# A change to a kernel

A Trainium2 kernel in Tile. Each change is traced through the code before it is run; then its result is given, and at the end why.

## The inputs

From the reference program:

~~~python
D_MODEL = 1024
BATCH = 1
SEQ = 1024
DEPTH = 1
CHUNK = 64
Q_BLOCK = 128
EPS = 1e-6
ATTN_HEADS = 16
HEAD_DIM = 64
Q_RANK = 256
KV_RANK = 128
IDX_HEADS = 16
IDX_DIM = 64
TOPK_MAX = 256
NUM_BUCKETS = 32
MAX_DISTANCE = 128
D_INNER = 2 * D_MODEL
SSD_HEADDIM = 64
SSD_HEADS = D_INNER // SSD_HEADDIM
SSD_GROUPS = 8
D_STATE = 128
CONV_W = 4
CONV_DIM = D_INNER + 2 * SSD_GROUPS * D_STATE
D_FF = -(-8 * D_MODEL // (3 * 256)) * 256
IN_SIZES = [Q_RANK, KV_RANK, IDX_DIM, IDX_HEADS, D_INNER, CONV_DIM, SSD_HEADS, D_MODEL, D_MODEL]
IN_COLS = int(sum(IN_SIZES))
IN_SPLITS = [int(v) for v in np.cumsum(IN_SIZES)[:-1]]
kernel_name = "hybrid_dsa_ssd_gated_block"
~~~

The reference program's inputs, by name, type and shape:

~~~text
x: float32 [1, 1024, 1024]
c: float32 [1, 1024]
positions: int32 [1, 1024]
ada_w: float32 [1024, 6144]
ada_b: float32 [6144]
pre_norm_mix: float32 [1024]
post_norm_mix: float32 [1024]
pre_norm_ffn: float32 [1024]
post_norm_ffn: float32 [1024]
w_in: float32 [1024, 8688]
q_norm: float32 [256]
kv_norm: float32 [128]
w_uq: float32 [256, 2048]
w_uv: float32 [16, 128, 64]
rel_bias: float32 [32, 16]
w_qidx: float32 [256, 1024]
kidx_norm: float32 [64]
conv_w: float32 [4, 4096]
conv_b: float32 [4096]
dt_bias: float32 [32]
a_log: float32 [32]
d_skip: float32 [32]
ssd_norm: float32 [2048]
w_o_attn: float32 [1024, 1024]
w_o_ssd: float32 [2048, 1024]
w_out: float32 [1024, 1024]
w_ffn_in: float32 [1024, 5632]
w_ffn_out: float32 [2816, 1024]
~~~

## The kernel

This version passes the check below. Parts that the changes do not touch are left out, as marked.

~~~python
import math
from contextlib import ExitStack, contextmanager
from itertools import zip_longest
import numpy as np
import concourse.bass as bass
import concourse.tile as tile
from concourse import mybir
F32 = mybir.dt.float32
F32R = mybir.dt.float32r
BF = mybir.dt.bfloat16
AF = mybir.ActivationFunctionType
OP = mybir.AluOpType
AX = mybir.AxisListType
P = 128
D = 1024
L = 1024
KT = D // P
NT = L // P
EPS = 1e-6
Q_RANK, KV_RANK, HEADS, HD = 256, 128, 16, 64
TOPK = 256
D_INNER, SSD_HEADS, GROUPS = 2048, 32, 8
D_FF = 2816
FT = D_FF // P
NEG = -1e30
BIGGEST = float(np.finfo(np.float32).max)
LOWEST = -BIGGEST
# ... lines 28 to 34 stand in the diff
EARLY = 20
KEPT = 2
POA_BOTH = 5
AT_IN_Q = 4
WARM = 8
Y_IN_Q = range(8, 12)
SK = 8
COLS = {}
_n = 0
for _name, _w in (("ada_b", 48), ("pre_mix", 8), ("post_mix", 8), ("pre_ffn", 8), ("post_ffn", 8),
                  ("q_norm", 2), ("kv_norm", 1), ("kidx_norm", 1), ("conv_b", 32), ("cw0", 32),
                  ("cw1", 32), ("cw2", 32), ("cw3", 32), ("ssd_norm", 16), ("c", 8)):
    COLS[_name] = (_n, _w)
    _n += _w
NVEC = _n
TC = dict(schedule_with_timeline_sim=True)
class Arena:
    def __init__(self, ctx, tc, tag, slots, cols):
        self.pool = ctx.enter_context(tc.tile_pool(name="arena" + tag, bufs=slots))
        self.slots, self.tag, self.cols = slots, tag, cols
    def __call__(self, name, shape=None, dt=F32):
        return self.pool.tile(list(shape or (P, self.cols)), dt, name=name, tag=self.tag, bufs=self.slots)
def build(tc, a, dbg=None, stop=99, slots=None):
    nc = tc.nc
    V, S, G, T, SP = nc.vector, nc.scalar, nc.gpsimd, nc.tensor, nc.sync
    ctx = ExitStack()
    n_slots = dict(H=32, Q=26, R=8, EV=9, raw=4, hi=3, lo=3)
    n_slots.update(slots or {})
    con = ctx.enter_context(tc.tile_pool(name="con", bufs=1))
    sm = ctx.enter_context(tc.tile_pool(name="sm", bufs=2))
    wp = ctx.enter_context(tc.tile_pool(name="wp", bufs=2))
    vp = ctx.enter_context(tc.tile_pool(name="vp", bufs=1))
    H_ = Arena(ctx, tc, "H", n_slots["H"], 512)
    Q = Arena(ctx, tc, "Q", n_slots["Q"], 512)
    R = Arena(ctx, tc, "R", n_slots["R"], 1024)
    EV = Arena(ctx, tc, "EV", n_slots["EV"], 512)
    pd = ctx.enter_context(tc.tile_pool(name="pd", bufs=3, space=bass.MemoryType.PSUM))
    ps = ctx.enter_context(tc.tile_pool(name="ps", bufs=5, space=bass.MemoryType.PSUM))
    dr = ctx.enter_context(tc.tile_pool(name="dr", bufs=1, space=bass.MemoryType.DRAM))
    def bank_d(name):
        return pd.tile([P, 512], F32, name=name, tag="d", bufs=3)
    def bank(name):
        return ps.tile([P, 512], F32, name=name, tag="s", bufs=5)
    def f(x):
        return x.bitcast(F32)
    def half(b):
        return slice(512 * b, 512 * b + 512)
    BS = (0, 1)
    ALL = slice(0, 512)
    P3 = ((0, 0), (0, 1), (1, 0))
    def dump(key, ap, idx=None):
        if dbg is not None and key in dbg:
            d = dbg[key] if idx is None else dbg[key][idx]
            SP.dma_start(d, ap)
    ends = {}
    @contextmanager
    def in_order(*engines, behind=False):
        traced = nc.cur_bb.bb.instructions
        n = len(traced)
        last = traced[-1]
        yield
        n = next(k for k in reversed(range(len(traced))) if traced[k] is last) + 1
        prev = dict(ends) if behind else {}
        for i in traced[n:]:
            if i.engine in engines:
                if i.engine in prev:
                    tc.add_manual_dep(i, prev[i.engine], mybir.DependencyInfo(
                        mybir.DependencyClass.NoSync, mybir.DependencyReason.DATA), reason="in_order")
                prev[i.engine] = i.name
        ends.update(prev)
    barrier = {}
    def behind(ins):
        i = ins.ins
        if i.engine in barrier:
            tc.add_manual_dep(i, barrier[i.engine], mybir.DependencyInfo(
                mybir.DependencyClass.NoSync, mybir.DependencyReason.DATA), reason="behind")
        return i.name
    class Stream:
        def __init__(self, tag, width, raw_bufs, hi_bufs, lo_bufs, ahead):
            self.q, self.used, self.tiles, self.ahead = [], 0, [], ahead
# ... lines 115 to 123 left out
        def load(self):
            src, kt = self.q[len(self.tiles)]
# ... lines 126 to 129 left out
            self.lo = behind(self.eng[len(self.tiles) % len(self.eng)].tensor_tensor(lo[:, :kt], raw[:, :kt], f(hi[:, :kt]), op=OP.subtract))
            self.tiles.append((hi, lo))
        def next(self):
            self.used += 1
            while len(self.tiles) < min(self.used - 1 + self.ahead, len(self.q)):
                self.load()
            return self.tiles[self.used - 1]
    W = Stream("w", 4, n_slots["raw"], n_slots["hi"], n_slots["lo"], n_slots["hi"] - 1)
    def small_weights(src, after=None):
# ... lines 139 to 154 left out
        o, _ = COLS[name]
# ... lines 156 to 205 left out
    def wpieces(ks, n=4):
        return [(W.next(), 0, ks[i:i + n]) for i in range(0, len(ks), n)]
# ... lines 208 to 259 left out
        return con.tile([P, 1024], F32, name="steady", tag="steady")
# ... lines 261 to 265 left out
    def ada_slow(j):
        at = col("ada_b", j)
        for h in range(2):
            t = wp.tile([P, 4, P], F32, name="adaw", tag="adaw", bufs=2).rearrange("p k m -> p (k m)")
# ... lines 270 to 272 left out
            last = next(i for i in reversed(nc.cur_bb.bb.instructions) if i.engine == mybir.EngineType.DVE)
# ... lines 274 to 280 left out
    def x_load(b, after):
        for k in range(KT):
# ... lines 283 to 286 left out
            after = nc.cur_bb.bb.instructions[-1].name
# ... lines 288 to 441 left out
        for _ in range(8):
# ... lines 443 to 447 left out
        t = vp.tile([P, NT, P], F32R, name="vt", bufs=1).rearrange("p (i k) n -> p i (k n)", i=2)
        yield t[:, 0], t[:, 1]
        for _ in range(5):
            yield Q("th", dt=F32R), Q("tl", dt=F32R)
    XC = {n: [] for n in ("1", "2", "3", "4")}
    for n, k0, b in (("11", 0, 0), ("21", 4, 0), ("22", 4, 1)):
        XC[n] = [(Hs[k0 + j][0][b], Hs[k0 + j][1][b]) for j in range(4)]
    dm1 = con.tile([P, 4], F32, name="dm1")
    V.tensor_tensor(dm1, mod[:, 4:8], mod[:, 0:4], op=OP.subtract)
    RAWS = [("w0", n_slots["raw"])] * 4 + [("uraw", 1), ("uh", 1), ("ul", 1)] + [("adaw", 2)] * 2
    raw_n = [0]
    def raw_tile(name):
        tag, bufs = RAWS[raw_n[0] % len(RAWS)]
        raw_n[0] += 1
        return wp.tile([P, 4, P], F32, name=name, tag=tag, bufs=bufs)
    def raw_load(name, ch, h):
        r = raw_tile(name)
        behind(SP.dma_start(r, a["w_in"][ch][:, 4 * h:4 * h + 4]))
        return r
    def pair_parts(src):
        hi = wp.tile([P, 4, P], F32R, name="phi", tag="w1", bufs=n_slots["hi"])
        lo = wp.tile([P, 4, P], F32R, name="plo", tag="w2", bufs=n_slots["lo"])
        behind(S.activation(hi, src, AF.Copy))
        behind(G.tensor_tensor(lo, src, f(hi), op=OP.subtract))
        return hi, lo
    def pair_product(p, w, x, start):
        for i in range(4):
            for k, (wi, xi) in enumerate(P3):
                T.matmul(p, w[wi][:, i], XC[x][i][xi], start=start and i == 0 and k == 0, stop=i == 3 and k == 2,
                         skip_group_check=True)
    def gate_pair(c0, d0, c1, d1):
        def store(t, dst, src=None):
            S.activation(t, t if src is None else src, AF.Silu)
            SP.dma_start(dst, t)
        a11, a12, w11 = ahead_w or (raw_load("a11", c0, 0), raw_load("a12", c0, 1), None)
        ahead_w.clear()
        a21, a22 = raw_load("a21", c1, 0), raw_load("a22", c1, 1)
        p, g0 = bank("p0"), EV("cg")
        pair_product(p, w11 or pair_parts(a11), "11", True)
        S.activation(g0, p, AF.Copy)
        yield
        s1, s2 = raw_tile("s1"), raw_tile("s2")
        G.tensor_tensor(s1, a21, a22, op=OP.add)
        G.tensor_tensor(s2, s1, a11, op=OP.subtract)
        p2 = bank_d("p2")
        pair_product(p2, pair_parts(a12), "21", True)
        V.tensor_tensor(g0, p2, g0, op=OP.add)
        store(g0, d0[:, half(0)])
        yield
        g1 = EV("cg")
        pair_product(p, pair_parts(s2), "2", False)
        S.activation(g1, p, AF.Copy)
        yield
        p5, u1 = bank("p5"), EV("cu")
        pair_product(p5, pair_parts(s1), "1", True)
        S.activation(u1, p5, AF.Copy)
        G.tensor_tensor(a21, a11, a21, op=OP.subtract)
        yield
        pair_product(p, pair_parts(a21), "3", False)
        V.tensor_tensor(u1, p, u1, op=OP.add)
        store(u1, d1[:, half(1)])
        G.tensor_tensor(a12, a12, s2, op=OP.subtract)
        yield
        pair_product(p5, pair_parts(a12), "22", False)
        V.tensor_tensor(g1, p5, g1, op=OP.add)
        store(g1, d0[:, half(1)])
        yield
        pair_product(p, pair_parts(a22), "4", False)
        store(EV("cu"), d1[:, half(0)], p)
        yield
    tiles = [(1 + t, d_z[t]) for t in range(2 * PAIRS)]
    ahead_w = [raw_load("a11", tiles[0][0], 0), raw_load("a12", tiles[0][0], 1)]
    ahead_w.append(pair_parts(ahead_w[0]))
    homes = t_homes()
    for j in range(4):
        x11, x12, x21, x22 = X0[j][0], X0[j][1], X0[4 + j][0], X0[4 + j][1]
        m4 = mod[:, 4 + j:5 + j]
        n_ins = len(nc.cur_bb.bb.instructions)
        V.tensor_tensor(x11, x12, x11, op=OP.subtract)
        V.scalar_tensor_tensor(x12, x22, dm1[:, j:j + 1], x12, op0=OP.add, op1=OP.subtract)
        V.scalar_tensor_tensor(x22, x22, m4, x11, op0=OP.add, op1=OP.subtract)
        V.scalar_tensor_tensor(x21, x21, m4, x22, op0=OP.add, op1=OP.subtract)
        for n, x in (("2", x22), ("1", x11), ("3", x12), ("4", x21)):
# ... lines 531 to 537 stand in the diff
    def wide(c, other=bank_d):
        W.plan(col_tile(a["w_in"][c]))
        p = [(other if b else bank_d)("pw") for b in BS]
        dense([(p[b], b, ALL) for b in BS], wpieces(ks8), Hs)
        return p
    def conv(ch, dst, other=bank_d):
        p = wide(17 + ch, other)
        ts = [EV("cv") for b in BS]
        for b in BS:
            S.activation(ts[b], p[b], AF.Identity, bias=col("conv_b", ch), scale=col("cw3", ch))
        for s, nm_ in ((1, "cw2"), (2, "cw1"), (3, "cw0")):
            w = col(nm_, ch)
            V.scalar_tensor_tensor(ts[0][:, s:], p[0][:, :512 - s], w, ts[0][:, s:], op0=OP.mult, op1=OP.add)
            V.scalar_tensor_tensor(ts[1][:, :s], p[0][:, 512 - s:], w, ts[1][:, :s], op0=OP.mult, op1=OP.add)
            V.scalar_tensor_tensor(ts[1][:, s:], p[1][:, :512 - s], w, ts[1][:, s:], op0=OP.mult, op1=OP.add)
        return [(ts[b], dst[:, half(b)]) for b in BS]
    def conv_out(outs):
        for t, dst in outs:
            S.activation(t, t, AF.Silu)
            SP.dma_start(dst, t)
    kept = steady()
    widx = kept[:, 896:1024].rearrange("p (t h) -> p t h", t=NT)
    xd = kept[:, 512:768].rearrange("p (t h) -> p t h", t=NT)
    def latents():
        rs = {}
        def squares(t, b, rows=P):
            sq = EV("sq")
            S.activation(sq[0:rows], lat[t][b][0:rows], AF.Square)
            return sq
        yield
        yield
        yield
        sums = [[squares(t, b) for t in range(2)] for b in BS]
        for b in BS:
            V.tensor_tensor(sums[b][0], sums[b][0], sums[b][1], op=OP.add)
        yield
        yield
        for b in BS:
            rs[b] = rstd([sums[b][0]], Q_RANK)
        yield
        yield
        for b in BS:
            pr = rspread(rs[b])
            for t in range(2):
                raw = lat[t][b]
                V.scalar_tensor_tensor(raw, raw, col("q_norm", t), pr, op0=OP.mult, op1=OP.mult)
                QN[t][0][b], QN[t][1][b] = split(Q, raw, "qn", lo_eng=G)
                dump("qn", raw, (t, slice(None), half(b)))
            yield
        sums = [squares(3, b, 64) for b in BS]
        yield
        yield
        for b in BS:
            rs[b] = rstd([sums[b]], 64, rows=64)
        sums = [squares(2, b) for b in BS]
        yield
        yield
        for b in BS:
            rs[2 + b] = rstd([sums[b]], KV_RANK)
            pr = rspread(rs[b])
            kn = EV("kn")
            V.scalar_tensor_tensor(kn[0:64], misc[b][0:64], col("kidx_norm")[0:64], pr[0:64], op0=OP.mult, op1=OP.mult)
            hi, lo = Q("ksh", dt=F32R), Q("ksl", dt=F32R)
            for o in (0, 64):
                S.activation(hi[o:o + 64], kn[0:64], AF.Copy)
                V.tensor_tensor(lo[o:o + 64], kn[0:64], f(hi[0:64]), op=OP.subtract)
            KS[0][b], KS[1][b] = hi, lo
            dump("kn", kn[0:64], (slice(None), half(b)))
            yield
        for b in BS:
            pt = bank("pmt")
            for t in range(4):
                T.transpose(pt[:, t * P:(t + 1) * P], misc[b][:, t * P:(t + 1) * P], ident)
            pt3 = pt.rearrange("p (t c) -> p t c", t=4)
            V.tensor_scalar(widx[:, 4 * b:4 * b + 4], pt3[:, :, 96:112], 1.0 / 32.0, None, op0=OP.mult)
            V.tensor_tensor(xd[:, 4 * b:4 * b + 4], pt3[:, :, 64:96], dtb[:, None, :].to_broadcast([P, 4, 32]), op=OP.add)
            yield
            kv, pr = lat[2][b], rspread(rs[2 + b])
            V.scalar_tensor_tensor(kv, kv, col("kv_norm"), pr, op0=OP.mult, op1=OP.mult)
            yield
# ... lines 618 to 627 stand in the diff
                kept[:, 512:768].rearrange("p (t h) -> p t h", t=NT), kept[:, 768:896].rearrange("p (c h) -> p c h", c=NCH))
    dt, acum, decay, cdec = consts(kept)
    def tied(ins, last):
        tc.add_manual_dep(ins.ins, last[ins.ins.engine], mybir.DependencyInfo(
            mybir.DependencyClass.NoSync, mybir.DependencyReason.DATA), reason="behind")
    def dt_part():
        tmp = [wp.tile([P, 4, P], F32, name="dt_tmp", tag="adaw", bufs=2).rearrange("p (i t) (u h) -> p i (t u) h", i=2, h=32)
               for _ in range(2)]
        e, q, pl, dA = (x[:, i] for x in tmp for i in range(2))
        last = {}
        for i in nc.cur_bb.bb.instructions:
            last[i.engine] = i.name
        S.activation(e, xd, AF.Abs)
        i = S.activation(e, e, AF.Exp, scale=-1.0).ins.name
        nA = con.tile([P, 32], F32, name="nA")
        tc.add_manual_dep(S.activation(nA, alb, AF.Exp).ins, i, mybir.DependencyInfo(
            mybir.DependencyClass.NoSync, mybir.DependencyReason.DATA), reason="behind")
        tied(V.tensor_scalar(q, e, 2.0, None, op0=OP.add), last)
        V.reciprocal(q, q)
        V.tensor_tensor(q, e, q, op=OP.mult)
        V.tensor_tensor(e, q, q, op=OP.mult)
        V.tensor_scalar(pl, e, 1.0 / 17.0, None, op0=OP.mult)
        for m in (15, 13, 11, 9, 7, 5, 3):
            V.scalar_tensor_tensor(pl, pl, 1.0 / m, e, op0=OP.add, op1=OP.mult)
        V.scalar_tensor_tensor(pl, pl, 1.0, q, op0=OP.add, op1=OP.mult)
        V.tensor_scalar(pl, pl, 2.0, None, op0=OP.mult)
        V.scalar_tensor_tensor(dt, xd, 0.0, pl, op0=OP.max, op1=OP.add)
        V.scalar_tensor_tensor(dA, dt, -1.0, nA[:, None, :].to_broadcast([P, NT, 32]), op0=OP.mult, op1=OP.mult)
        yield
        pc = bank("pcum")
        pcv = pc[:, 0:256].rearrange("p (c t h) -> p c t h", c=NCH, t=2)
        dAv = dA.rearrange("p (c t) h -> p c t h", t=2)
        T.matmul(pc[:, 0:256], tri, dA.rearrange("p t h -> p (t h)"), start=True, stop=False)
        T.matmul(pcv[:, :, 1, :], ones, dAv[:, :, 0, :], start=False, stop=True)
        ptot = bank("ptot")
        T.matmul(ptot[:, 0:128], ones, dAv[:, :, 0, :], start=True, stop=False)
        T.matmul(ptot[:, 0:128], ones, dAv[:, :, 1, :], start=False, stop=True)
        V.tensor_copy(acum.rearrange("p t h -> p (t h)"), pc[:, 0:256])
        tot = e[:, 0:NCH, :]
        V.tensor_copy(tot.rearrange("p c h -> p (c h)"), ptot[:, 0:128])
        V.tensor_tensor(decay.rearrange("p (c t) h -> p c t h", t=2), tot[:, :, None, :].to_broadcast([P, NCH, 2, 32]),
                        acum.rearrange("p (c t) h -> p c t h", t=2), op=OP.subtract)
        S.activation(decay, decay, AF.Exp)
        S.activation(cdec, tot, AF.Exp)
        yield
        for b in BS:
            pa = bank("pacT")
            for t in range(4):
                T.transpose(pa[0:32, t * P:(t + 1) * P], acum[:, 4 * b + t, :], ident)
            for dst, fn in ((d_ac, AF.Copy), (d_ea, AF.Exp)):
                t = EV("acT")[0:32]
                S.activation(t, pa[0:32], fn)
                S.dma_start(dst[2 * b:2 * b + 2].rearrange("c h l -> h c l"), t.rearrange("h (c l) -> h c l", c=2))
        dump("dt", dt)
        dump("acum", acum)
        S.dma_start(d_kept, kept[:, 0:896])
    if stop <= 1:
        ctx.close()
        return
    QT0 = 2
    acc = {i: (Q if i < 4 else R)(f"acc{i}") for i in range(QT0, NT)}
    wq = [None]
    def index_queries(c):
        if c % 2 == 0:
            wq[0] = small_weights(a["w_qidx"][c // 2])
        pq = [bank("pqi") for b in BS]
        dense([(pq[0][:, 256:512], 0, slice(256, 512)), (pq[1], 1, ALL)], [(wq[0], 2 * (c % 2), [0, 1])], QN)
        qss = []
        for hh in range(2):
            o, oo = 64 * hh, 64 - 64 * hh
            qs = []
            for b in BS:
                t = Q("qs", dt=F32R)
                cl = slice(256, 512) if b == 0 else ALL
                pv = pq[b][o:o + 64, cl]
                S.activation(t[o:o + 64, cl], pv, AF.Copy)
                V.tensor_tensor(t[oo:oo + 64, cl], pv, f(t[o:o + 64, cl]), op=OP.subtract)
                qs.append(t)
            qss.append(qs)
        return qss
# ... lines 708 to 731 left out
    class Ranked:
        def __init__(self, tiles, eng):
            self.tiles, self.eng = tiles, eng
            self.n = [(i + 1) * P for i in tiles]
            for name in ("c", "ce", "cand", "cnt", "kk", "ks", "sg", "tm"):
                setattr(self, name, sm.tile([P, len(tiles)], F32, name=name + "_", tag=name + eng, bufs=1))
# ... lines 738 to 740 left out
        def rows(self):
            return [(x, acc[i][:, 0:self.n[x]]) for x, i in enumerate(self.tiles)]
        def count(self, op, at, eng):
            for x, y in self.rows():
                a_ = at if isinstance(at, float) else at[:, x:x + 1]
                o, jk = self.cnt[:, x:x + 1], self.junk[:, 0:self.n[x]]
                if eng == "v" or (eng == "sv" and x):
                    if eng == "sv":
                        jk = self.late[:, 0:self.n[x]]
                    V.tensor_scalar(jk, y, a_, 0.0, op0=op, op1=OP.add, accum_out=o)
                else:
                    S.activation(jk, y, AF.Sign, scale=-1.0, bias=a_, accum_out=o)
        def take(self, eng):
            self.count(OP.is_ge, self.cand, eng)
            E, tm = self.small, self.tm
            by_sign = {"v": 0, "sv": 1, "s": len(self.tiles)}[eng]
            if by_sign < len(self.tiles):
# ... lines 758 to 762 left out
        def start(self):
            for (x, y), i in zip(self.rows(), self.tiles):
                V.memset(y[0:64, self.n[x] - 64:self.n[x]], LOWEST)
                dump("iscore", y, (i, slice(None), slice(0, self.n[x])))
            self.count(OP.is_ge, 0.0, "v")
# ... lines 768 to 798 left out
        def mark(self):
            for x, y in self.rows():
                V.tensor_scalar(y, y, self.c[:, x:x + 1], self.sg[:, x:x + 1], op0=OP.subtract, op1=OP.mult)
            self.count(OP.is_gt, 0.0, "v")
            V.tensor_scalar(self.tm, self.cnt, -1.0, float(TOPK), op0=OP.mult, op1=OP.add)
            for x, d in self.rows():
# ... lines 805 to 809 left out
                V.tensor_scalar(MK[self.tiles[x]], run, 1.0, -NEG, op0=OP.subtract, op1=OP.mult)
# ... lines 811 to 847 left out
    for _ in zip_longest(*(g.bits() for g in groups)):
# ... lines 849 to 963 left out
    def weave(x, nx, y, ny, z=iter(()), nz=0, lead=1):
        i = j = k = 0
        while i < nx or j < ny:
            if j >= ny or (i < nx and i * ny <= j * nx * lead):
                next(x, None)
                i += 1
            else:
                next(y, None)
                j += 1
            while k < nz and k * (nx + ny) < nz * (i + j):
                next(z, None)
# ... lines 975 to 984 left out
    def attention(steps, beside, fill, nf):
        ahead = biases(*steps[0])
        for n, s_ in enumerate(steps + [None]):
# ... lines 988 to 991 left out
                    vt = vp.tile([P, NT, P], F32, name="vt", bufs=1)
                    SP.dma_start(vt, d_v[hp])
                    att["w"] = small_weights(a["w_uq"][hp], rows[1]), vt
                uq, vt = att["w"]
                PR = {}
                nms, ahead = ahead, biases(*steps[n + 1]) if n + 1 < len(steps) else None
                nxt = att_scores(u, uq, nms, PR)
            prev = att.get("prev")
            out, turns = (att_out(*prev), 2 * prev[1] + 2) if prev else (iter(()), 0)
            order = [nxt]
            for i in range(4):
                order += [out] * (-(-(i + 1) * turns // 4) - order.count(out)) + [nxt]
            order.append(out)
            k = 0
            for i, g in enumerate(order):
                next(g, None)
                if n and i in (2, 5, 8):
                    next(slow, None)
                while k < nf[n] and k * len(order) < nf[n] * (i + 1):
                    next(fill, None)
                    k += 1
            if s_ is not None:
                att["prev"] = (hp, u, vt, PR)
            beside()
    rows, turn_ = [], [0]
    slow = (x for j in range(16, 48) for x in ada_slow(j))
    def ada_next():
        turn_[0] += 1
        if turn_[0] > 4:
            next(sums, None)
    def gate(c, dst, fn, scale=1.0, other=bank):
        p = wide(c, other)
        for b in BS:
            t = EV("g")
            S.activation(t, p[b], fn, scale=scale)
            SP.dma_start(dst[:, half(b)], t)
    KH = FT // 2
    d_t = dr.tile([4, 4, P, KH, P], F32, name="d_t")
    units = iter([(c, k0) for c in range(4) for k0 in (0, 4, 8)])
    sum_bufs = [wp.tile([P, 4, P], F32, name="adaw", tag="adaw", bufs=2) for _ in range(2)]
    both = vp.tile([P, NT, P], F32, name="vt", bufs=1)
    sum_bufs += [both[:, 0:4], both[:, 4:8]]
    def weight_sums(c, k0):
        n = min(4, KH - k0)
        b11, b12, b21, b22 = (x[:, 0:n] for x in sum_bufs)
        for x, t, o in ((b11, c, 0), (b12, 4 + c, 0), (b22, 4 + c, KH), (b21, c, KH)):
            tc.add_manual_dep(SP.dma_start(x, a["w_ffn_out"][t][:, o + k0:o + k0 + n]).ins, W.issue, mybir.DependencyInfo(
                mybir.DependencyClass.NoSync, mybir.DependencyReason.DATA), reason="behind")
        G.tensor_tensor(b11, b12, b11, op=OP.subtract)
        G.tensor_tensor(b12, b22, b12, op=OP.subtract)
        G.tensor_tensor(b22, b22, b11, op=OP.subtract)
        G.tensor_tensor(b21, b22, b21, op=OP.subtract)
        for i, x in enumerate((b11, b22, b12, b21)):
            SP.dma_start(d_t[i, c][:, k0:k0 + n], x)
    def ssd_sums():
        for c in range(4):
            for k0 in (0, 4):
                x, y, z = (EV("wsum", (P, 4, P)) for _ in range(3))
                def load(d, t, o):
                    tc.add_manual_dep(SP.dma_start(d, a["w_o_ssd"][t][:, o + k0:o + k0 + 4]).ins, ada_after[0], mybir.DependencyInfo(
                        mybir.DependencyClass.NoSync, mybir.DependencyReason.DATA), reason="behind")
                def store(i, d):
                    SP.dma_start(d_s[i, c][:, k0:k0 + 4], d)
                load(x, c, 0)
                load(y, 4 + c, 0)
                load(z, 4 + c, SK)
                yield
                G.tensor_tensor(x, y, x, op=OP.subtract)
                store(0, x)
                yield
                G.tensor_tensor(y, z, y, op=OP.subtract)
                store(2, y)
                yield
                G.tensor_tensor(z, x, z, op=OP.subtract)
                store(1, z)
                load(x, c, SK)
                yield
                G.tensor_tensor(x, x, z, op=OP.add)
                store(3, x)
    sums = ssd_sums()
    def conv_tile(t):
        conv_out(conv(*t))
        conv_n[0] += 1
        if conv_n[0] > FILL.count("x") - 12:
            weight_sums(*next(units))
    pend, conv_n = [], [0]
    def conv_steps(ch, dst):
        W.plan(col_tile(a["w_in"][17 + ch]))
        w = wpieces(ks8)
        ends = sm.tile([P, 3], F32, name="ends")
        def tap(t, p, b, s, nm_):
            c = col(nm_, ch)
            V.scalar_tensor_tensor(t[:, s:], p[:, :512 - s], c, t[:, s:], op0=OP.mult, op1=OP.add)
            if b:
                V.scalar_tensor_tensor(t[:, :s], ends[:, 3 - s:], c, t[:, :s], op0=OP.mult, op1=OP.add)
        def first(t, p, b):
            S.activation(t, p, AF.Identity, bias=col("conv_b", ch), scale=col("cw3", ch))
            if b == 0:
                V.tensor_copy(ends, p[:, 509:512])
            tap(t, p, b, 1, "cw2")
        def others(t, p, b):
            tap(t, p, b, 2, "cw1")
            tap(t, p, b, 3, "cw0")
        def end(t, p, b):
            th = EV("th")
            S.activation(th, t, AF.Tanh)
            V.scalar_tensor_tensor(t, th, 1.0, t, op0=OP.add, op1=OP.mult)
            SP.dma_start(dst[:, half(b)], t)
        for b in BS:
            p, t = bank_d("pw"), EV("cv")
            for _ in dense_steps(p, b, w, Hs):
                if pend:
                    pend.pop(0)()
                yield
            pend.extend(lambda f_=f_, t=t, p=p, b=b: f_(t, p, b) for f_ in (first, others, end))
            pend.pop(0)()
            yield
    def gate_steps(c, dst):
        W.plan(col_tile(a["w_in"][c]))
        w = wpieces(ks8)
        for b in BS:
            p = bank_d("pw")
            yield from dense_steps(p, b, w, Hs)
            t = EV("g")
            S.activation(t, p, AF.Tanh, scale=0.5)
            SP.dma_start(dst[:, half(b)], t)
            yield
    def woven():
        for kind in WOVEN:
            if kind == "a":
                t = next(n_a)
                yield from gate_steps(49 + t, d_sga[t])
            else:
                tiles = group_tiles(next(n_x))
                for t in tiles:
                    yield from conv_steps(*t)
    n_x, n_z, n_a = iter(range(5, GROUPS)), iter(range(2 * PAIRS, 16)), iter(range(8))
    for kind in FILL:
        if kind == "x":
            conv_tile(next(convs))
        elif kind == "z":
            t = next(n_z)
            if t in (8, 10, 12):
                if t == 8:
                    dts = dt_part()
                next(dts, None)
            gate(1 + t, d_z[t], AF.Silu)
            if t == 9:
                ada_after = [W.issue]
            if t == 12:
                rows.append(ada_rows())
        else:
            t = next(n_a)
            gate(49 + t, d_sga[t], AF.Tanh, 0.5)
    rows.append(W.issue)
    halved = col("conv_b", 0, 5 * 32)
    V.tensor_scalar(halved, halved, 0.5, None, op0=OP.mult)
    units = [(hp, u) for hp in range(8) for u in U_ORDER]
    fill = woven()
    with in_order(mybir.EngineType.PE):
        attention(units, ada_next, fill, [2, 2, 4, 4] * 8 + [0])
        for _ in fill:
            pass
        while pend:
            pend.pop(0)()
    for _ in range(39):
        ada_next()
    for _ in slow:
# ... lines 1160 to 1227 left out
            zy = vp.tile([P, NT, P], F32, name="vt", bufs=1).rearrange("p k m -> p (k m)") if (4 * g + c) % 3 == 0 else R("zy")
# ... lines 1229 to 1309 left out
    def beside():
# ... lines 1311 to 1354 left out
        def two_tiles(src, ts):
            W.plan(col_tile(src[ts[0]]) + col_tile(src[ts[1]])[:1])
            return [wpieces(ks8), [(W.next(), 0, ks8[:4]), (small_weights(src[ts[1]][:, 4:8]), 0, ks8[4:])]]
# ... lines 1358 to 1388 left out
    with in_order(mybir.EngineType.PE):
        prev = done = None
        for n, s_ in enumerate([(c, g) for g in range(GROUPS) for c in range(NCH)] + [None]):
# ... lines 1392 to 1394 left out
            for _ in range(0 if s_ else 4):
                next(filler, None)
            for i, g in enumerate(steps):
                next(g)
                if i == 0 and done:
                    squares(*done)
                while k < nf and (i >= (0, 3, 5)[k] if nf == 3 else k * len(steps) < nf * (i + 1)):
                    next(filler, None)
# ... lines 1403 to 1405 left out
        for _ in filler:
# ... lines 1407 to 1423 left out
    after = {}
# ... lines 1425 to 1442 left out
        after[i1.engine], after[i2.engine] = i1.name, i2.name
# ... lines 1444 to 1548 left out
    first_w = W.next()
# ... lines 1550 to 1553 left out
    vts = vp.tile([P, NT, P], F32, name="vt", bufs=1).rearrange("p (i k) n -> p i (k n)", i=2)
# ... lines 1555 to 1610 left out
    def ssd_step(x, nxt):
        i, c = x
        ahead_of(x)
        for (_, work), got in zip(tasks[x], loaded[x]):
# ... lines 1615 to 1617 left out
        w = [first_w if x == (1, 0) else W.next(), W.next()]
# ... lines 1619 to 1654 left out
    with in_order(mybir.EngineType.PE):
        norm = [ry(0), ry(1)]
        W.eng[:] = [V]
        extra = con.tile([P, 2, 4, P], F32R, name="steady", tag="steady")
        W.spare = extra[:, 0], extra[:, 1]
        W.ahead, W.n = W.ahead + 1, 0
        for n, x in enumerate(SEQ):
            ssd_step(x, (SEQ + SEQ1)[n + 1])
            if n in (3, 5, 7, 10):
                next(norm[n >= 7])
        out = []
        for t, _ in enumerate(mixed(0, MG[0], out)):
# ... lines 1667 to 1669 left out
        for n, x in enumerate(SEQ1):
            ssd_step(x, (SEQ1 + [None])[n + 1])
            next(rest)
        out = []
        for t, _ in enumerate(mixed(1, MG[1], out)):
            for _ in range((1, 1, 0, 1, 1, 0, 0, 0)[t]):
                next(rest)
# ... lines 1677 to 1679 left out
        return wp.tile([P, 4, P], F32, name=name, tag="w" + str(part), bufs=(n_slots["raw"], n_slots["hi"], n_slots["lo"])[part])
# ... lines 1681 to 1703 left out
    held, lower_n, sum_n, ahead = {}, [0], [0], [None]
    def sum_tile(name):
        tag, bufs = SUMS[sum_n[0] % 5]
        sum_n[0] += 1
        return wp.tile([P, 4, P], F32, name=name, tag=tag, bufs=bufs)
# ... lines 1709 to 1724 left out
                both = vp.tile([P, NT, P], F32, name="vt", bufs=1)
# ... lines 1726 to 1797 left out
    with in_order(mybir.EngineType.PE, behind=True):
        fill, rest = early(range(EARLY)), residual_steps(1, *out, y1)
        for n in (2, 1, 12, 4):
            for _ in range(n):
                next(fill)
            next(rest)
        next(rest, None)
        ffn_sums(x1, y1)
        parts_eng[0] = G
        for _ in fill:
# ... lines 1808 to 1811 left out
    vts = vp.tile([P, NT, P], F32, name="vt", bufs=1).rearrange("p (i k) n -> p i (k n)", i=2)
# ... lines 1813 to 2063 left out
~~~

## The check

Each version is built for the chip and then run in the instruction-level simulator with its race detector on. The run must end, and the outputs must be finite and agree with the reference within bounds. A version can fail by a data race, a semaphore race, a deadlock, NaN or inf, wrong values, a read of memory that it has not written, or a refusal by the build. The simulator fills memory that was never written with NaN and refuses most reads of bytes that still belong to an earlier tile. Tile gives a tile its slot at its first write; tiles of one tag take their slots in the order in which the code first writes them, while other ready work may be reordered; a deadlock over slots is found when the kernel is built.

## Change 1, to the kernel above

~~~diff
--- before.py
+++ after.py
@@ -28,7 +28,7 @@
 QC = 256
 ORDERED = (mybir.EngineType.PE, mybir.EngineType.Activation, mybir.EngineType.DVE)
 PAIRS, BETWEEN = 4, (1, 1, 1, 1)
-FILL = "x" * (20 - sum(BETWEEN)) + "z" * 8 + "a" * 8
+FILL = "x" * (16 - sum(BETWEEN)) + "z" * 8 + "a" * 8 + "x" * 4
 WOVEN = "XXX"
 U_ORDER = (0, 1, 2, 3)
 NCH = L // QC
@@ -531,7 +531,7 @@
             hi, lo = next(homes)
             split_to(x, hi, lo)
             XC[n].append((hi, lo))
-        for i in nc.cur_bb.bb.instructions[n_ins:] if j > 1 else ():
+        for i in nc.cur_bb.bb.instructions[n_ins:] if j else ():
             if i.engine in copied:
                 tc.add_manual_dep(i, copied[i.engine], mybir.DependencyInfo(
                     mybir.DependencyClass.NoSync, mybir.DependencyReason.DATA), reason="behind")
@@ -618,10 +618,10 @@
     with in_order(mybir.EngineType.PE):
         norms, convs = latents(), iter([x for g in range(5) for x in group_tiles(g)])
         for i in range(PAIRS):
-            for _ in gate_pair(*tiles[2 * i], *tiles[2 * i + 1]):
-                next(norms, None)
             for _ in range(BETWEEN[i]):
                 conv_out(conv(*next(convs), bank))
+                next(norms, None)
+            for _ in gate_pair(*tiles[2 * i], *tiles[2 * i + 1]):
                 next(norms, None)
     def consts(kept):
         return (kept[:, 0:256].rearrange("p (t h) -> p t h", t=NT), kept[:, 256:512].rearrange("p (t h) -> p t h", t=NT),
~~~

### Trace

1. The diff, hunk by hunk.
 - `FILL`: was 16 x, 8 z, 8 a; now 12 x, 8 z, 8 a, 4 x. It moves four `conv_tile` calls, with their `weight_sums`, behind the z and a gates. Tags touched: `adaw`, `vt`, `d`, W's `w0`/`w1`/`w2`, `EV`, and `d_t` in DRAM.
 - `if j > 1` becomes `if j`: the NoSync edges to `copied` also cover j=1.
 - PAIRS loop: each `conv(..., bank)` now precedes its `gate_pair`, with one `next(norms)` after it. It touches `s`, `d`, W and `EV`.

2. Are the counts still right? `BETWEEN` takes 4 of the conv tiles and FILL takes 16 either way. `FILL.count("x") - 12` is 4, so `weight_sums` runs for `conv_n` 5 to 16. That is 12 calls, equal to the 12 entries of `units`, which is rebound only after FILL. No iterator runs out.

3. When do those calls come now? Calls 5 to 12 (8 units) come before the z tiles. Calls 13 to 16 (4 units) come after all eight z and eight a gates. Before the change all twelve preceded every z.

4. Who shares their buffers? `sum_bufs = [wp.tile(... tag="adaw", bufs=2) for _ in range(2)]` is created once, and both tiles are first written at conv 5. They take both `adaw` slots. Their last access is the twelfth `weight_sums`, now at the very end of FILL.

5. At z with t == 8, `dts = dt_part()` and `next(dts)` create `tmp`: two more tiles with `tag="adaw", bufs=2`. First write of one: `S.activation(e, xd, AF.Abs)`. It needs a slot, and a slot is freed only when a `sum_bufs` tile has had its last access. Previously that last access preceded t=8. Now it is four units later in the code. Can the scheduler simply run those later units first, since they do not read `tmp`?

6. What do the late units need? Their loads have `tc.add_manual_dep(SP.dma_start(...).ins, W.issue, ...)`. The assignment of `W.issue` is among the left-out lines, but its name and `rows.append(W.issue)` tie it to the weight stream. Independently of it, the stream's progress has to be traced.

7. At t == 10 the second `next(dts)` emits `pc = bank("pcum")`, first written by `T.matmul(pc[:, 0:256], tri, dA...)`. `dA` is a view of `tmp`, computed from `e`, so this matmul waits for the `adaw` slots. Gate 10 then runs `wide(c, bank)`, whose b=1 result is a tile of the same tag `s`. First writes within a tag keep code order: gate 10's `s` tile cannot be written before `pcum` and `ptot`. So gate 10's b=1 matmuls wait on `dA`.

8. Gate 10's W pieces: `wpieces(ks8)` gives 2 pieces, each holding a `w1` and a `w2` slot, 3 of each. They are not released until the b=1 matmuls read them. From gate 10 on, z tiles 10 to 15, the eight a gates and four convs ask for 2 pieces each: 18 calls, 36 pieces, against 3 hi slots and 4 raw slots. The stream stops within a few pieces, far before convs 13 to 16. The later gates' b=1 banks are in the `s` queue behind `pcum` as well.

9. Closing the loop: the last unit's loads are ordered behind the W issue for conv 16; that load needs freed raw slots; those need hi/lo slots; those need gate 10's matmuls; those need `pcum`; it needs `dA` in `tmp`; `tmp` needs an `adaw` slot; the slot needs the last unit. This is a cycle. The four late units sit on the far side of it, and the `W.issue` edge holds them there.

10. Does `both` on tag `vt` add a cycle? The next printed `vt` tile is attention's, after FILL. It does not.

11. PAIRS loop: `gate_pair` yields 7 times, and 7 + 1 over four pairs is 32 advances of `norms` as before. `ahead_w` keeps two `w0` raws and one `w1`/`w2` pair while the conv's 2 pieces take two raws and two pairs: 4 of 4 and 3 of 3. It fits. The first `norms` step is an empty yield, so no latent is read early.

12. The edges for j=1 are same-engine NoSync edges. The filling of `copied` stands in left-out lines, so no cycle can be shown there. Extra order alone removes no wait.

13. Weighing: the `adaw` overlap is structural, met by every order that keeps tag order. The tiles are not released early, so a race or stale read is not the first effect. The forecast is a slot deadlock, found when the kernel is built, caused by `dt_part` wanting `adaw` while `sum_bufs` is alive through the moved x tiles.

Verdict before the run: it deadlocks (chance of passing: 4 in 100).

### Result

The version deadlocked.

~~~text
DeadlockException: Deadlock detected!
Tile steady_5185 (needed by I-5186, InstDMACopy from kernel.py::263) is waiting for a slot of tag 'steady' (without tag= or offset=, a tile's tag is its name) of pool 'con' (bufs=1); all of that tag's slots are held by steady_854.
Tile vt_6307 (needed by I-6308, InstDMACopy from kernel.py::993) is waiting for a slot of tag 'vt' (without tag= or offset=, a tile's tag is its name) of pool 'vp' (bufs=1); all of that tag's slots are held by vt_3744.
Tile dt_tmp_4789 (needed by I-4791, InstActivation from kernel.py::640) is waiting for a slot of tag 'adaw' of pool 'wp' (bufs=2); all of that tag's slots are held by adaw_3742, adaw_3743.
Tile whi_5035 (needed by I-5038, InstActivation from kernel.py::129) is waiting for a slot of tag 'w1' of pool 'wp' (bufs=3); all of that tag's slots are held by whi_4961, whi_4967, whi_5029.
Tile wraw_5196 (needed by I-5199, InstDMACopy from kernel.py::128) is waiting for a slot of tag 'w0' of pool 'wp' (bufs=4); all of that tag's slots are held by wraw_5034, wraw_5119, wraw_5125, wraw_5190.
If the tiles on a line above must be live at the same time, raise bufs= for their tag or give some of them another tag.
  line 2059, in kernel: with tile.TileContext(nc, **TC) as tc:
~~~

## Trying a fix

Step 5 found it: `dt_tmp_4789` waits for tag `adaw`, whose 2 slots `adaw_3742` and `adaw_3743` are the `sum_bufs` tiles kept alive by convs 13 to 16. Steps 7 to 9 close the cycle through `w1` and `w0`. All twelve units must precede `dt_part`.

~~~diff
--- before.py
+++ after.py
@@ -1073,5 +1073,5 @@
         conv_out(conv(*t))
         conv_n[0] += 1
-        if conv_n[0] > FILL.count("x") - 12:
+        if conv_n[0] <= 12:
             weight_sums(*next(units))
     pend, conv_n = [], [0]
~~~

Calls 1 to 12 now consume all 12 `units` before the first z gate, so both `adaw` tiles can be released without the late convs, which keep their place in `FILL`. The sums start four convs earlier, but after the last `gate_pair` in the code, so `adaw` and `vt` wait only for older tiles. No tile is added. A fault in the late convs or attention that the deadlock hid remains possible, but no printed line points to one. Chance of passing: 87 in 100.

The patched version passed the check.

The pass confirms that ending all twelve units at conv call 12 cures the fault for the check; nothing was run on a chip. "All twelve units must precede `dt_part`" is too strong: separate slots for `sum_bufs` would also part the two uses, though that was not run. The closing of the cycle rests on left-out lines for `W.issue`. Given up is the move of the last four units behind the gates. The four late convs stay there. No hunk was tested alone.

## Why change 1 failed

The deciding rule, from the check's description, is that a tag's tiles are first written in the order in which the code writes them. Before the change all 16 x came ahead of any z, so the last access of `sum_bufs` came before `dt_part` in the code. The patched version restores that protection with 12 x ahead: `if conv_n[0] <= 12:` ends the units there.

On a chip. The build stops while the instructions are being ordered, so no program exists and nothing reaches a chip.

The trace in hindsight. Steps 4 to 9 decided it and hold. The recount agrees: 12 units, eight early and four late; 18 calls and 36 pieces from gate 10 on; 32 advances of `norms`. Step 6, and the `W.issue` edge in step 9, rested on left-out lines; the stalled `w1` and `w0` tiles support them. Step 10 holds too: the `vt` wait in the message is likely an effect of the same late units. The patched version keeps the changed `FILL`, the reordered PAIRS loop and the `if j` edges and passes, which settles the doubts of steps 11 and 12 for this check.

To carry over. When work is moved later past other code, find the last access of every long-lived tile it uses, and check whether a tile of the same tag is first written in between with no other slot of the tag to take, and whether the moved work must wait for that write or for something behind it, here through PSUM bank order and the weight stream.
